# A change to a kernel

A Trainium2 kernel in raw Bass. Each change is traced through the code before it is run; then its result is given, and at the end why.

## The inputs

From the reference program:

~~~python
D_MODEL = 1024
BATCH = 1
SEQ = 512
DEPTH = 2
EXPAND = 2
E_WIDTH = EXPAND * D_MODEL
CONV_W = 3
CHUNK = 128
SG_HEADS = 8
SG_HEAD_DIM = E_WIDTH // SG_HEADS
N_MIXERS = 2
N_A = (DEPTH + 1) // 2
N_B = DEPTH // 2
EPS = 1e-6
kernel_name = "hybrid_shortconv_gmlp_adaln_encoder"
_drawn_inputs = setup_inputs
def setup_inputs(seed: int = 0) -> dict:
    key = jax.random.key(seed)
    ks = jax.random.split(key, 16)
    f32 = jnp.float32
    D, E = D_MODEL, E_WIDTH
    x = jax.random.normal(ks[0], (BATCH, SEQ, D), f32)
    c = jax.random.normal(ks[1], (BATCH, D), f32)
    norm_g = 1.0 + 0.05 * jax.random.normal(ks[2], (DEPTH, D), f32)
    w_mod = 0.2 * D ** -0.5 * jax.random.normal(ks[3], (DEPTH, D, 3 * D), f32)
    b_mod = 0.02 * jax.random.normal(ks[4], (DEPTH, 3 * D), f32)
    a_w_in = D ** -0.5 * jax.random.normal(ks[5], (N_A, D, 4 * E), f32)
    a_w_conv = CONV_W ** -0.5 * jax.random.normal(ks[6], (N_A, E, CONV_W), f32)
    a_w_out = E ** -0.5 * jax.random.normal(ks[7], (N_A, E, D), f32)
    b_w_in = D ** -0.5 * jax.random.normal(ks[8], (N_B, D, 3 * E), f32)
    b_ln_g = 1.0 + 0.05 * jax.random.normal(ks[9], (N_B, E), f32)
    b_ln_b = 0.02 * jax.random.normal(ks[10], (N_B, E), f32)
    b_w_s = CHUNK ** -0.5 * jax.random.normal(ks[11], (N_B, SG_HEADS, CHUNK, CHUNK), f32)
    b_b_s = 1.0 + 0.1 * jax.random.normal(ks[12], (N_B, SG_HEADS, CHUNK), f32)
    b_w_out = E ** -0.5 * jax.random.normal(ks[13], (N_B, E, D), f32)
    final_g = 1.0 + 0.05 * jax.random.normal(ks[14], (D,), f32)
    return {"x": x, "c": c, "norm_g": norm_g, "w_mod": w_mod, "b_mod": b_mod,
            "a_w_in": a_w_in, "a_w_conv": a_w_conv, "a_w_out": a_w_out,
            "b_w_in": b_w_in, "b_ln_g": b_ln_g, "b_ln_b": b_ln_b,
            "b_w_s": b_w_s, "b_b_s": b_b_s, "b_w_out": b_w_out,
            "final_g": final_g}
def setup_inputs(seed=0):
    import zlib
    import numpy as np
    out = dict(_drawn_inputs(seed))
    spreads = {}
    factors = {'norm_g': 5.288, 'b_mod': 3.064, 'b_ln_g': 45.952, 'b_ln_b': 189.746, 'b_b_s': 23.921}
    for name, (base, spread) in spreads.items():
        noise = np.random.default_rng([zlib.crc32(name.encode()), seed]).standard_normal(out[name].shape)
        drawn = base * np.exp(spread * noise) if base else spread * noise
        out[name] = __import__('jax').numpy.asarray(drawn.astype(out[name].dtype))
    for name, factor in factors.items():
        out[name] = (out[name] * factor).astype(out[name].dtype)
    return out
~~~

## The kernel

This version passes the check below. Parts that the changes do not touch are left out, as marked.

~~~python
from contextlib import ExitStack
import numpy as np
import concourse.bass as bass
from concourse import mybir
F32 = mybir.dt.float32
F32R = mybir.dt.float32r
ACT = mybir.ActivationFunctionType
ALU = mybir.AluOpType
P = 128
D = 1024
S = 512
E = 2048
KD = D // P
KE = E // P
NCH = S // P
HALF = S // 2
# ... lines 17 to 21 left out
SQUARES = KD + 2
# ... lines 23 to 42 left out
S_AT = [[q for q, what in enumerate(START_ORDER) if what == f"s{kp}"] for kp in range(4)]
# ... lines 44 to 56 left out
for _g, _names in enumerate(ORDER):
# ... lines 58 to 64 left out
for _g, _names in enumerate(ORDER_B):
    for _name in _names.split():
        NTH_B[0 if _name == "Q3" and (0, "Q3") not in NTH_B else _g, _name] = len(NTH_B) + 1
N_W = 3584
V_OPS = ("B11", "B21", "T1", "T2", "T3", "T4", "B22")
# ... lines 70 to 75 stand in the diff
             [(19, 0), (19, 1), (11, 0), (11, 1), (21, 0), (21, 1), (22, 0)],
             [(22, 1), (23, 0), (23, 1)]]
ACC_AT = {10: 0, 12: 1, 14: 2, 16: 3, 18: 4, 8: 5, 9: 6, 13: 7, 15: 8, 17: 9, 19: 0, 11: 1, 20: 6, 21: 5, 22: 2, 23: 3}
BY_FOLDS = [10, 12, 14, 16, 18]
# ... lines 80 to 84 left out
FOLD_AT = {g: at + n for groups, at, _ in FOLDS.values() for n, g in enumerate(groups)}
# ... lines 86 to 96 left out
C_LNB = C_LNG + KE
C_FG = C_LNB + KE
C_CONV = C_FG + KD
N_COL = C_CONV + 3 * KE
def build(nc, stream, xt, cols_d, wst_d, bs_d, out):
    ctx = ExitStack()
    with ctx:
        def sb(name, shape, dt=F32):
            return ctx.enter_context(nc.sbuf_tensor(name, shape, dt))
        def sem(name):
            return ctx.enter_context(nc.semaphore(name))
        base = (nc.sbuf_base + 31) // 32 * 32
        sb("arena", [P, 204 * 256])
        def at_kb(name, kb, shape, dt=F32):
            return nc.alloc_sbuf_tensor_at(name, shape, dt, offset=base + 1024 * kb)
        x_s = at_kb("x_s", 0, [P, KD, S])
        w_hi_s = at_kb("w_hi_s", 24, [P, RING, SLOT], F32R)
        w_lo_s = at_kb("w_lo_s", 40, [P, RING, SLOT], F32R)
        x_sq = at_kb("x_sq", 124, [P, KD, S])
        hf = at_kb("hf", 140, [P, KD, S])
        acc_s = at_kb("acc_s", 198, [P, 2, S])
# ... lines 118 to 122 left out
        s_hi = at_kb("s_hi", 92, [P, 4, 4, HALF], F32R)
        s_lo = at_kb("s_lo", 108, [P, 4, 4, HALF], F32R)
        s_f = at_kb("s_f", 108, [P, 4, 4, HALF])
        y32 = at_kb("y32", 124, [P, KE, S])
        raw_m = at_kb("raw_m", 172, [P, SLOT])
        zs = at_kb("zs", 188, [P, 2, S])
        pc = at_kb("pc", 192, [P, 2, 3, HALF])
        acc_a = at_kb("acc_a", 56, [P, 4, HALF])
        acc_b = at_kb("acc_b", 198, [P, 6, HALF])
        w_hi = at_kb("w_hi", 0, [P, RING, SLOT], F32R)
        w_lo = at_kb("w_lo", 16, [P, RING, SLOT], F32R)
        x = at_kb("x", 32, [P, KD, S])
        ws = at_kb("ws", 172, [P, 8, P])
        vn = at_kb("vn", 28, [P, 2, S])
        xv_hi = [at_kb(f"xv_hi{n}", kb, [P, 2048], F32R) for n, kb in enumerate((32, 0, 8))]
        xv_lo = [at_kb(f"xv_lo{n}", kb, [P, 2048], F32R) for n, kb in enumerate((40, 16, 24))]
        t1_v = at_kb("t1_v", 48, [P, 2048])
        pc1_v = at_kb("pc1_v", 198, [P, 2, S])
# ... lines 141 to 143 left out
        pc_b = at_kb("pc_b", 198, [P, 2, 3, HALF])
        x_b = at_kb("x_b", 0, [P, KD, S])
        w_hi_b = at_kb("w_hi_b", 28, [P, RING, SLOT], F32R)
        w_lo_b = at_kb("w_lo_b", 44, [P, RING, SLOT], F32R)
        y_hi = at_kb("y_hi", 92, [P, KE, S], F32R)
        y_lo = at_kb("y_lo", 124, [P, KE, S], F32R)
        raw_l = at_kb("raw_l", 60, [P, 4, SLOT])
        rs_bc = at_kb("rs_bc", 188, [P, 8 * P])
        bs_bc = at_kb("bs_bc", 192, [P, 8 * P])
        term = at_kb("term", 196, [P, 2, P])
        h_hi = at_kb("h_hi", 60, [P, KD, S], F32R)
        h_lo = at_kb("h_lo", 76, [P, KD, S], F32R)
        raw = at_kb("raw", 156, [P, RING, SLOT])
# ... lines 157 to 162 stand in the diff
        amp = sb("amp", [P, 2 * KD])
        variance = sb("variance", [P, NCH])
        rstd = sb("rstd", [P, NCH])
        ln_rstd = sb("ln_rstd", [P, NCH])
# ... lines 167 to 183 left out
        pp = [ctx.enter_context(nc.psum_tensor(f"pp{b}", [P, S], F32)) for b in range(4)]
        p_aux = ctx.enter_context(nc.psum_tensor("p_aux", [P, 4, S], F32))
        p_small, p_rstd = p_aux[:, 0, :], p_aux[:, 1, :]
        p_pair = [p_aux[:, 2 + u, :] for u in range(2)]
        rs_kept = nc.dram_tensor("rs_kept", (1, 8 * P), F32, kind="Internal").ap()
        even_kept = nc.dram_tensor("even_kept", (1, HALF * len(BY_FOLDS)), F32, kind="Internal").ap()
        gate_kept = nc.dram_tensor("gate_kept", (1, 10 * P), F32, kind="Internal").ap()
        x_kept = nc.dram_tensor("x_kept", (P, KD, S), F32, kind="Internal").ap()
        x_of = [x, x_b]
        bank_a_b, bank_b_b, bank_c_b = [p_pair[0], p_pair[1]], [pp[2], pp[0]], [pp[3], pp[1]]
        bank_a = [pp[0], p_pair[1]]
        bank_b = [pp[1], pp[2]]
        bank_c = [p_pair[0], pp[3]]
# ... lines 197 to 210 left out
        sq_ready = sem("sq_ready")
# ... lines 212 to 219 left out
        diag_ready, rstd_bc = sem("diag_ready"), sem("rstd_bc")
# ... lines 221 to 230 left out
        s_sum_b, s_hi_cut_b, s_cut_b = sem("s_sum_b"), sem("s_hi_cut_b"), sem("s_cut_b")
        t_sum_b, t_hi_cut_b, t_cut_b = sem("t_sum_b"), sem("t_hi_cut_b"), sem("t_cut_b")
        b11_hi_b, b11_cut_b, b2_in_b = sem("b11_hi_b"), sem("b11_cut_b"), [sem(f"b2_in_b{g}") for g in range(2)]
        neg_b, lo_begun_b = sem("neg_b"), sem("lo_begun_b")
# ... lines 235 to 240 stand in the diff
        t_sum, t_hi_cut, t_cut = sem("t_sum"), sem("t_hi_cut"), sem("t_cut")
        prod, copied, c_sum = sem("prod"), sem("copied"), sem("c_sum")
        conv_in, conv_mid, z_done, y_made, y_hi_cut = (sem(n) for n in ("conv_in", "conv_mid", "z_done", "y_made",
                                                                       "y_hi_cut"))
# ... lines 245 to 266 left out
        ALL = slice(0, S)
        halves = [slice(0, HALF), slice(HALF, S)]
# ... lines 269 to 289 left out
        def v_half(h):
            return slice(1024 * h, 1024 * (h + 1))
# ... lines 292 to 305 left out
        p_half = [p_rstd, p_pair[0]]
# ... lines 307 to 310 left out
        def _(sp):
            for k in range(4):
                sp.dma_start(x_s[:, 2 * k:2 * k + 2, :], xt[:, 2 * k:2 * k + 2, :]).then_inc(x_in[k], 16)
            for q, what in enumerate(START_ORDER[:Q_RING]):
# ... lines 315 to 435 left out
            def fetch_x(k):
                sp.dma_start(x_b[:, 2 * k:2 * k + 2, :], x_kept[:, 2 * k:2 * k + 2, :]).then_inc(x_back[k], 16)
# ... lines 438 to 445 left out
            for w in range(W_BOUT + 9, W_BOUT + 11):
                load_late(w)
            for w in range(W_BOUT + 11, W_END):
                load_late(w)
# ... lines 450 to 458 stand in the diff
            pool.memset(ident[:, :], 0.0).then_inc(consts, 1)
            pool.memset(ones[:, :], 1.0).then_inc(consts, 1)
            pool.wait_ge(consts, 2)
            pool.affine_select(out=ident[:, :], in_=ident[:, :], compare_op=ALU.not_equal, fill=1.0, base=0,
# ... lines 463 to 476 left out
            for k in range(N_RSQRT):
# ... lines 478 to 483 left out
                if k == 0:
                    for n, w in enumerate(BY_DMA):
# ... lines 486 to 549 left out
                if k == 0:
                    pool.wait_ge(rs_in, 16)
                    for n in range(7):
# ... lines 553 to 561 left out
                                           ).then_inc(even_row, 16)
                        else:
                            pool.wait_ge(even_row, 16)
                            pool.dma_start(mod_even[:, :], even_kept.rearrange("o (n p) -> p (o n)", p=P),
# ... lines 566 to 571 stand in the diff
                act.sem_inc(s, FREE)
            act.sem_inc(copied, OFF)
            act.sem_inc(copied_b, OFF)
            def cut_hi(w, slot, land, first=False, to=w_hi):
# ... lines 576 to 578 left out
                act.activation(to[:, slot[0], :], raw[:, slot[1], :], ACT.Copy).then_inc(hi_cut, 1)
            def cut_hi_start(w):
                slot, land = w_at(w)
                cut_hi(w, (w % 4, slot), land, first=w <= AHEAD, to=w_hi_s)
                if w in BY_DMA:
                    act.activation(w_lo_s[:, w % 4, :], raw[:, slot, :], ACT.Copy, scale=-1.0).then_inc(neg_w, 1)
# ... lines 585 to 588 left out
            def h_tiles(layer, done, tiles, at):
                for k in tiles:
                    act.wait_ge(h_scaled, done + k + 1)
                    if not layer:
                        for to, by in ((h_hi[:, k, at], h_hi_cut), (hf[:, k, at], h_made)):
                            act.activation(to, hf[:, k, at], ACT.Identity, scale=amp[:, k:k + 1],
                                           bias=mod[:, k:k + 1]).then_inc(by, 1)
                        continue
                    act.activation(staged(layer, k, at), staged(layer, k, at), ACT.Identity,
                                   scale=amp[:, KD * layer + k:KD * layer + k + 1],
                                   bias=mod[:, 3 * KD * layer + k:3 * KD * layer + k + 1]).then_inc(h_made, 1)
                    act.wait_ge(h_made, done + k + 1)
                    act.activation(h_hi[:, k, at], staged(layer, k, at), ACT.Copy).then_inc(h_hi_cut, 1)
            act.dma_start(cols[:, :], cols_d[:, :]).then_inc(cols_in, 16)
            act.wait_ge(cols_in, 16)
            act.activation(silu_c[:, :], cols[:, C_C:C_C + KD], ACT.Silu).then_inc(sc_ready, 1)
            for k in range(KD):
                act.wait_ge(x_in[k // 2], 16)
                act.activation(x_squared(k), x_s[:, k, :], ACT.Square).then_inc(sq_ready, 1)
            def begin_sum(kp):
# ... lines 609 to 611 left out
                act.activation(acc_s[:, kp % 2, :], raw_s[:, slot, 0:S], ACT.Copy,
                               scale=silu_c[:, 0:1]).then_inc(acc_begun, 1)
            for kp, before, after in ((0, [0], [2]), (1, [1], []), (2, [3, 5], [4, 6]), (3, [], [7])):
                if kp == 0:
# ... lines 616 to 618 left out
                    for st in range(2):
                        ins = act.activation(work[:, 0, P * st:P * (st + 1)], ident[:, :], ACT.Copy,
                                             scale=rstd[:, st:st + 1])
# ... lines 622 to 636 left out
            def cut_b11(i, g, first=False):
# ... lines 638 to 643 left out
                act.activation(hi, b11, ACT.Copy).then_inc(b11_hi, 1)
            def hi_b2(i, g, first=False):
# ... lines 646 to 649 left out
                act.activation(wh[par][:, B_2:B_11], raw[:, 2 * par + 1, :], ACT.Copy)
            def neg_b2(i, g):
                par = g % 2
                act.activation(wl[par][:, B_2:B_11], raw[:, 2 * par + 1, :], ACT.Copy, scale=-1.0).then_inc(neg, 1)
            def hi_t(i, g, n, first=False):
# ... lines 655 to 657 left out
                at = slice(1024 * n, 1024 * (n + 1))
                act.activation(wh[g % 2][:, at], wt[g % 2][:, at], ACT.Copy).then_inc(t_hi_cut, 1)
            def copy_p(i, g, n, early=False):
# ... lines 661 to 663 left out
                act.activation(pc[:, g % 2, (0, 2, 1)[n], :], bank_a[g % 2][:, 0:HALF], ACT.Copy).then_inc(copied, 1)
            def hi_s(n):
                act.wait_ge(s_sum, (1, 2, 4, 3)[n])
                act.activation(s_hi[:, n, :, :], s_f[:, n, :, :], ACT.Copy).then_inc(s_hi_cut, 1)
            def conv_centre(i, u):
# ... lines 669 to 671 left out
                act.activation(work[:, u, :], tmp[:, 2 + u, :], ACT.Copy,
                               scale=cols[:, bass.ds(2 * i + (C_CONV + KE + u), 1)]).then_inc(conv_mid, 1)
            def silu_z(i, u):
                act.wait_ge(c_sum, of_pair(i, 2, 3, OFF + 2 + u))
                act.activation(zs[:, u, :], zs[:, u, :], ACT.Silu, scale=(1.0, -1.0)[u]).then_inc(z_done, 1)
            hi_s(0)
            hi_s(1)
            for u in range(2):
                act.wait_ge(blocks, FREE + 9)
                act.activation(tmp[:, 2 + u, :], pp[u][:, :], ACT.Copy).then_inc(cg_ready, 1)
# ... lines 682 to 686 left out
            for u in range(2):
                act.wait_ge(xh_used, u + 1)
                act.activation(work[:, u, :], tmp[:, 2 + u, :], ACT.Copy,
                               scale=cols[:, C_CONV + KE + u:C_CONV + KE + u + 1]).then_inc(conv_first, 1)
            hi_s(2)
            for u in range(2):
                act.wait_ge(blocks, FREE + 10 + u + 1)
                act.activation(tmp[:, u, :], p_pair[u][:, :], ACT.Silu).then_inc(sz_ready, 1)
# ... lines 695 to 736 left out
            def cut_hi_first(w):
                act.wait_ge(landed[w % 4], 16 * (w // 4 + 15))
                act.wait_ge(prod, made(PAIRS - 1, 2, "Q3"))
                act.activation(w_hi[:, w % 4, :], raw[:, w % 4, :], ACT.Copy).then_inc(hi_cut, 1)
            def y_high(n, name):
                act.wait_ge(prod, made(PAIRS - 1, 3, name))
                act.wait_ge(y_made, n + 1)
                act.activation(y_hi[:, 2 * n:2 * n + 2, :], y32[:, 2 * n:2 * n + 2, :], ACT.Copy).then_inc(y_hi_cut, 1)
# ... lines 745 to 772 left out
            def fold_move(j, s):
# ... lines 774 to 779 left out
                act.activation(dst[0:PH], src[PH:P, :, 0:P], ACT.Copy)
                act.activation(dst[PH:P], src[0:PH, :, P:2 * P], ACT.Copy).then_inc(fold_moved, 1)
            def square_x(layer, j):
                for u in range(2):
                    act.wait_ge(x_updated, 2 * j + (X_STEPS * layer + FREE + u + 2))
                    act.wait_ge(sq_added, 2 * j + (SQ_START + SQ_STEPS * layer + 1))
                    act.activation(tmp[:, 2 + u, :], x_of[layer][:, bass.ds(2 * j + u, 1), :] if not isinstance(j, int)
                                   else x_of[layer][:, 2 * j + u, :], ACT.Square).then_inc(sq_ready, 1)
            def square_half(layer, half):
                for u in range(2):
# ... lines 790 to 792 left out
                    act.activation(work[:, 1, HALF * u:HALF * (u + 1)], x_of[layer][:, 6 + u, halves[half]],
                                   ACT.Square).then_inc(sq_ready, 1)
# ... lines 795 to 807 left out
            h_tiles(1, KD, [0, 1], halves[0])
            cut_hi_late(last, 3)
            h_tiles(1, KD, [2, 3, 4], halves[0])
            square_half(0, 1)
            h_tiles(1, KD, [5], halves[0])
            cut_hi_late(W_BV // 4, 0)
            h_tiles(1, KD, [6, 7], halves[0])
            h_tiles(1, 2 * KD, range(6), halves[1])
            cut_hi_late(W_BV // 4, 1)
            h_tiles(1, 2 * KD, [6, 7], halves[1])
# ... lines 818 to 828 left out
            def hi_s_b(n):
                act.wait_ge(s_sum_b, (1, 2, 4, 3)[n])
                act.activation(s_hi[:, n, :, :], s_f[:, n, :, :], ACT.Copy).then_inc(s_hi_cut_b, 1)
# ... lines 832 to 836 left out
            def cut_b11_b(i, g):
# ... lines 838 to 840 left out
                act.activation(wh_b[g][:, B_11:N_W].rearrange("p (k e) -> p k e", e=P), r[:, :, 0, :],
                               ACT.Copy).then_inc(b11_hi_b, 1)
            def hi_b2_b(i, g):
                act.wait_ge(landed[2 * g + 1], landed_b(i))
                free_b(i, g, "Q3")
                act.activation(wh_b[g][:, B_2:B_11], raw[:, 2 * g + 1, :], ACT.Copy)
            def neg_b2_b(g):
                act.activation(wl_b[g][:, B_2:B_11], raw[:, 2 * g + 1, :], ACT.Copy, scale=-1.0).then_inc(neg_b, 1)
            def hi_t_b(i, g, n):
                act.wait_ge(t_sum_b, of_b(i, g, 3, (1, 3)[n]))
                free_b(i, g, "Q4")
                at = slice(1024 * n, 1024 * (n + 1))
                act.activation(wh_b[g][:, at], wt_b[g][:, at], ACT.Copy).then_inc(t_hi_cut_b, 1)
            def copy_p_b(i, g, n):
                act.wait_ge(prod_b, made_b(i, g, ("Q1", "Q6", "Q7")[n]))
                act.wait_ge(c_sum_b, of_b(i, g, 3, OFF - 3))
                act.activation(pc_b[:, g, (0, 2, 1)[n], :], bank_a_b[g][:, 0:HALF], ACT.Copy).then_inc(copied_b, 1)
            def gelu_u(i):
                for u in range(2):
                    act.wait_ge(c_sum_b, of_b(i, 0, 3, OFF + 2 + u))
                    act.activation(tmp[:, 2 + u, :], tmp[:, 2 + u, :], ACT.Gelu, scale=(1.0, -1.0)[u]).then_inc(u_done, 1)
            def silu_z_b(i):
                for u in range(2):
                    act.wait_ge(c_sum_b, of_b(i, 1, 3, OFF + 2 + u))
                    act.activation(tmp[:, u, :], tmp[:, u, :], ACT.Silu, scale=(1.0, -1.0)[u]).then_inc(z_done_b, 1)
            def v_high(n, h):
                act.activation(xv_hi[V_SPACE[n]][:, v_half(h)], v_raw(V_OPS[n])[:, v_half(h)], ACT.Copy).then_inc(v_hi, 1)
            def v_both(n):
                for h in range(2):
                    act.activation(xv_lo[V_SPACE[n]][:, v_half(h)], v_raw(V_OPS[n])[:, v_half(h)], ACT.Copy,
                                   scale=-1.0).then_inc(v_neg, 1)
                for h in range(2):
                    v_high(n, h)
            def copy_v(e, n):
                act.wait_ge(v_prod, V_NTH[("Q1", "Q7", "Q6")[n], e])
                act.activation(pc_v(e, n), p_aux[:, e, :], ACT.Copy).then_inc(v_copied, 1)
            def gelu_v(nth, c, st):
                act.wait_ge(v_sum, nth)
                act.activation(v_out(c, st), v_out(c, st), ACT.Gelu, scale=(1.0, -1.0)[c - 2]).then_inc(v_gelu, 1)
# ... lines 880 to 958 left out
            def cut_hi_first_b(w):
                act.wait_ge(landed[w % 4], 16 * (w // 4 + 15 + UZ_SLOTS // 4))
                act.wait_ge(prod_b, made_b(PAIRS - 1, 1, "Q5"))
                act.activation(w_hi_b[:, w % 4, :], raw[:, w % 4, :], ACT.Copy).then_inc(hi_cut, 1)
            def y_high_b(n, name):
                act.wait_ge(prod_b, made_b(PAIRS - 1, 1, name))
                act.wait_ge(y_made_b, n + 1)
                act.activation(y_hi[:, 2 * n:2 * n + 2, :], y32[:, 2 * n:2 * n + 2, :], ACT.Copy).then_inc(y_hi_cut, 1)
# ... lines 967 to 979 left out
            silu_z_b(last)
            for n in range(6, PAIRS):
                y_high_b(n, "Q3")
            for j in range(DPAIRS - 1):
# ... lines 984 to 995 stand in the diff
                pe.sem_inc(s, FREE)
            def unit(out, stationary, rhs_hi, rhs_lo, kts, first, last, beside=None):
                for n, kt in enumerate(kts):
                    hi, lo = stationary(n)
# ... lines 1000 to 1032 left out
            def half_sums(layer, half):
                pe.wait_ge(sq_added, SQ_START + SQ_STEPS * layer + 1 + 6 + half + 1)
                for st in range(2):
                    pe.matmul(p_half[half][:, st:st + 1], ssum[:, HALF * half + P * st:HALF * half + P * (st + 1)],
                              ones[:, 0:1], start=st == 0, stop=False, skip_group_check=True)
                pe.wait_ge(sq_ready, KD + SQUARES * layer + 6 + 2 * half + 2)
                for st in range(2):
                    mm = pe.matmul(p_half[half][:, st:st + 1], work[:, 1, HALF + P * st:HALF + P * (st + 1)],
                                   ones[:, 0:1], start=False, stop=True, skip_group_check=True)
                mm.then_inc(stat_sum, 1)
            def broadcast(out, n, at):
                pe.wait_ge(diag_ready, n)
                pe.matmul(out, ones[:, :], work[:, 0, at], start=True, stop=True).then_inc(rstd_bc, 1)
# ... lines 1046 to 1051 left out
            def direct_columns(kp, j):
                slot, land = s_at(kp, j)
                pe.wait_ge(ms_in[slot], land)
                for n in range(2):
                    for t in range(4):
                        mm = pe.matmul(p_small[:, WIDE_AT + WIDE * t:WIDE_AT + WIDE * (t + 1)],
                                       raw_s[:, slot, S * n + P * t:S * n + P * (t + 1)], silu_w[:, 2 * j + n, :],
# ... lines 1059 to 1070 left out
            broadcast(p_rstd[:, :], 2, ALL)
# ... lines 1072 to 1075 left out
            for kp in range(4):
                w = (0, 1, 3, 4)[kp]
                pe.wait_ge(hi_cut, CUT_ORDER.index(w) + 1)
                def part(b, u, n, stationary, moving, start, stop):
                    at = slice(S * n + P * (2 * b + u), S * n + P * (2 * b + u + 1))
# ... lines 1081 to 1101 left out
                for u in range(2):
                    for n in range(2):
                        k = 2 * kp + n
                        at = slice(256 * (k % 4) + P * u, 256 * (k % 4) + P * (u + 1))
                        mm = unit(p_pair[u][:, :], lambda _: (w_hi_s[:, w % 4, at], w_lo_s[:, w % 4, at]),
# ... lines 1107 to 1125 left out
            def own(t, kh):
                return [lambda k, a=a: a[:, 4 * kh + k, halves[t]] for a in (h_hi, h_lo)]
# ... lines 1128 to 1130 left out
            left, right = halves
# ... lines 1132 to 1201 left out
            def last_out_product(layer, w0):
                for half in range(2):
                    for s in range(4):
                        out_slot(layer, w0, DPAIRS - 1, s)
                        for u in range(2):
                            if s == 0:
                                pe.wait_ge(x_updated, X_STEPS * layer + FREE + 4 + 2 * half + u)
                            mm = unit(pp[last_bank(layer, half) + u][:, 0:HALF], weights(s, u, out_ring[layer]), rows(y_hi, halves[half]),
                                      rows(y_lo, halves[half]), range(4 * s, 4 * s + 4), s == 0, s == 3)
# ... lines 1211 to 1216 left out
                            if half == 1 and s == 1 and u == 1:
                                broadcast(p_half[0][:, 0:HALF], 2 * layer + 3, slice(0, HALF))
# ... lines 1219 to 1226 left out
            def v_tile(st, s, n):
                kt = 2 * s + n
                left_hi, left_lo = (a[:, kt, P * st:P * (st + 1)] for a in (h_hi, h_lo))
                right_hi, right_lo = (a[:, s, S * n:S * (n + 1)] for a in (w_hi, w_lo))
# ... lines 1231 to 1233 left out
            for half in range(2):
# ... lines 1235 to 1238 left out
                for s in range(4):
# ... lines 1240 to 1248 left out
                    if half == 0 and s == 2:
                        broadcast(p_half[1][:, 0:HALF], 4, slice(HALF, S))
# ... lines 1251 to 1261 left out
            def v_product(out, n, e, left, fresh):
                space = V_SPACE[n]
                pe.wait_ge(v_hi, 2 * n + 2)
                tokens = slice(P * e, P * (e + 1))
                for k in range(4):
                    moving = xv_hi[space][:, S * k:S * (k + 1)]
# ... lines 1268 to 1274 left out
                for k in range(4):
                    mm = pe.matmul(out, left[0](k)[:, tokens], xv_lo[space][:, S * k:S * (k + 1)], start=False, stop=k == 3,
# ... lines 1277 to 1325 left out
            def mix(i):
                pe.wait_ge(sv_used, 2 * i + 2)
                pe.wait_ge(vn_cut, 4 * i + 4)
                for u in range(2):
                    for n in range(NCH):
                        at = slice(P * n, P * (n + 1))
# ... lines 1332 to 1355 left out
                    pe.wait_ge(c_sum_b, OFF + 3 * 2 * PAIRS)
                out_product(1, W_BOUT, j)
            last_out_product(1, W_BOUT)
            half_sums(1, 1)
# ... lines 1360 to 1365 stand in the diff
                dve.sem_inc(s, FREE)
            dve.sem_inc(x_updated, 1)
            dve.sem_inc(c_sum, OFF)
            dve.sem_inc(c_sum_b, OFF)
            at = [0]
# ... lines 1371 to 1395 left out
            def start_tile(kp, kt):
                (slot, land), n = s_at(kp, kt // 2), kt % 2
                a, w = acc_s[:, kp % 2, :], raw_s[:, slot, S * n:S * (n + 1)]
                if n == 0:
                    dve.wait_ge(ms_in[slot], land)
                if kt > 2 * S_DIRECT[kp]:
                    dve.wait_ge(*start_at)
                    ins = dve.scalar_tensor_tensor(out=a, in0=w, scalar=silu_c[:, kt:kt + 1], in1=a,
                                                   op0=ALU.mult, op1=ALU.add)
                else:
                    ins = dve.tensor_scalar(a, w, silu_c[:, kt:kt + 1], None, ALU.mult)
# ... lines 1407 to 1414 left out
            def mod_half(src, landed_at, group, half, n, wait_acc=None):
# ... lines 1416 to 1421 left out
                for k in range(4):
                    kt = 4 * half + k
                    w = src[:, HALF * k:HALF * (k + 1)]
                    if kt == 0:
                        ins = dve.tensor_scalar(a, w, silu_c[:, kt:kt + 1], None, ALU.mult)
                    else:
                        if k:
                            after(at[0])
                        ins = dve.scalar_tensor_tensor(out=a, in0=w, scalar=silu_c[:, kt:kt + 1], in1=a,
                                                       op0=ALU.mult, op1=ALU.add)
# ... lines 1432 to 1446 left out
            def add_squares(layer, ready, n, src, where):
                dve.wait_ge(sq_ready, ready + (KD + SQUARES * layer))
                dve.wait_ge(sq_added, n + (SQ_START + SQ_STEPS * layer))
                dve.tensor_tensor(ssum[:, where], ssum[:, where], src, ALU.add).then_inc(sq_added, 1)
            def rsqrt(k, src, scale, n):
                dve.tensor_scalar(variance[:, 0:n], src, scale, EPS, ALU.mult, ALU.add).then_inc(var_ready, 1)
            def diagonals(k, n, first, each=False):
                dve.wait_ge(power_ready, k)
                for st in range(n):
                    ins = dve.tensor_scalar(work[:, 0, P * (first + st):P * (first + st + 1)], ident[:, :],
                                            rstd[:, st:st + 1], None, ALU.mult)
# ... lines 1458 to 1463 left out
            def scale_pair(kp, scale, where, layer=1):
                for k in (2 * kp, 2 * kp + 1):
                    scale_tile(k, scale, where, layer)
            def scale_tile(k, scale, where, layer):
                dve.tensor_tensor(staged(layer, k, where), (x if layer else x_s)[:, k, where], scale,
                                  ALU.mult).then_inc(h_scaled, 1)
# ... lines 1470 to 1480 left out
            for k in range(1, KD):
                dve.wait_ge(sq_ready, k + 1)
# ... lines 1483 to 1491 left out
            for st in range(2, 4):
                ins = dve.tensor_scalar(work[:, 0, P * st:P * (st + 1)], ident[:, :], rstd[:, st:st + 1], None,
                                        ALU.mult)
            ins.then_inc(diag_ready, 1)
            start_tiles(0, 7)
            def start_amp(kp):
# ... lines 1498 to 1501 left out
                step(dve.scalar_tensor_tensor(out=amp[:, k:k + 2], in0=small_pair(kp, 0), scalar=1.0,
                                              in1=cols[:, C_BMOD + KD + k:C_BMOD + KD + k + 2],
                                              op0=ALU.add, op1=ALU.add))
                m = step(dve.tensor_tensor(mod[:, k:k + 2], small_pair(kp, 2),
                                           cols[:, C_BMOD + k:C_BMOD + k + 2], ALU.add))
                after(m)
                dve.tensor_tensor(amp[:, k:k + 2], amp[:, k:k + 2], cols[:, C_NORM + k:C_NORM + k + 2],
                                  ALU.mult).then_inc(amp_ready, 1)
# ... lines 1510 to 1512 left out
            dve.wait_ge(rstd_bc, 1)
# ... lines 1514 to 1544 left out
            def h_part(t, kh):
                return hf[:, 4 * kh:4 * kh + 4, halves[t]]
            def s_sum_at(n):
# ... lines 1548 to 1553 left out
                else:
                    dve.wait_ge(s_sum, (n + 1) // 2)
                    ins = dve.scalar_tensor_tensor(out=out, in0=s_f[:, n // 2, :, :], scalar=-1.0,
                                                   in1=h_part(0, n // 2), op0=ALU.mult, op1=ALU.subtract)
# ... lines 1558 to 1582 left out
            def t_low(i, g, n):
                par, part = g % 2, slice(1024 * n, 1024 * (n + 1))
# ... lines 1585 to 1588 left out
            def c_second(g, part, add):
                out, c = gates[g % 4][:, 1, part], bank_c[g % 2][:, 0:HALF]
                if g % 4 == 1:
                    ins = dve.scalar_tensor_tensor(out=out, in0=c, scalar=-1.0, in1=add, op0=ALU.mult,
# ... lines 1593 to 1596 left out
            def c_22(i, g):
                dve.wait_ge(prod, made(i, g, "Q5"))
                dve.wait_ge(copied, of_pair(i, g, 3, OFF + 3))
                c_second(g, halves[1], pc[:, g % 2, 1, :])
# ... lines 1601 to 1604 left out
            def c_12(i, g):
                dve.wait_ge(prod, made(i, g, "Q3"))
                c_second(g, halves[0], pc[:, g % 2, 2, :])
            def conv_input(i):
                dve.wait_ge(c_sum, of_pair(i, 1, 3, OFF + 3))
                dve.tensor_tensor(tmp[:, 2:4, :], tmp[:, 2:4, :], tmp[:, 0:2, :], ALU.mult).then_inc(conv_in, 1)
            def conv_tap(i, u, t, n=None):
                w = cols[:, bass.ds(2 * i + (C_CONV + KE * t + u), 1)]
                if n is not None:
                    after(n)
                to, fro = ((1, S), (0, S - 1)) if t == 0 else ((0, S - 1), (1, S))
                return step(dve.scalar_tensor_tensor(out=work[:, u, to[0]:to[1]], in0=tmp[:, 2 + u, fro[0]:fro[1]],
                                                     scalar=w, in1=work[:, u, to[0]:to[1]],
                                                     op0=ALU.mult, op1=ALU.add))
# ... lines 1619 to 1621 left out
            def silu_mul(i, n):
                dve.wait_ge(z_done, 2 * i)
                after(n)
                step(dve.tensor_tensor(work[:, :, :], work[:, :, :], zs[:, :, :], ALU.mult))
            def make_y(i, n):
                after(n)
                dve.wait_ge(c_sum, of_pair(i, 3, 3, OFF + 3))
                dve.tensor_tensor(y32[:, bass.ds(2 * i, 2), :], work[:, :, :], tmp[:, 0:2, :],
                                  ALU.mult).then_inc(y_made, 1)
# ... lines 1631 to 1638 left out
            for u in range(2):
                dve.wait_ge(cg_ready, u + 1)
                dve.wait_ge(blocks, FREE + 10)
                dve.tensor_tensor(tmp[:, 2 + u, :], tmp[:, 2 + u, :], pp[2 + u][:, :],
                                  ALU.mult).then_inc(xh_used, 1)
# ... lines 1644 to 1656 left out
            for u in range(2):
                after(n[u])
                dve.wait_ge(sz_ready, u + 1)
                n[u] = step(dve.tensor_tensor(work[:, u, :], work[:, u, :], tmp[:, u, :], ALU.mult))
            for u in range(2):
                after(n[u])
                dve.wait_ge(blocks, FREE + 14 + u + 1)
                ins = dve.tensor_tensor(y32[:, u, :], work[:, u, :], pp[2 + u][:, :], ALU.mult)
# ... lines 1665 to 1735 left out
            def update_x(layer, j):
                for u in range(2):
# ... lines 1738 to 1740 left out
                    dve.scalar_tensor_tensor(out=xa, in0=pp[out_bank(layer, j) + u][:, :], scalar=gate(layer, 2 * j + u), in1=xa,
                                             op0=ALU.mult, op1=ALU.add).then_inc(x_updated, 1)
                for u in range(2):
                    add_squares(layer, 2 * j + (u + 1), 2 * j + (u + 1), tmp[:, 2 + u, :], ALL)
            def update_half(layer, half):
                w = (W_AOUT, W_BOUT)[layer]
                for u in range(2):
# ... lines 1748 to 1752 left out
                    dve.scalar_tensor_tensor(out=xa, in0=pp[last_bank(layer, half) + u][:, 0:HALF],
                                             scalar=gate(layer, 6 + u), in1=xa,
                                             op0=ALU.mult, op1=ALU.add).then_inc(x_updated, 1)
# ... lines 1756 to 1777 left out
            def add_odd(used, nth):
                dve.wait_ge(acc_used, used)
                dve.tensor_tensor(every_other(mod, 2 * KD + 6), every_other(p_small, 6),
                                  every_other(cols, C_BMOD + 2 * KD + 6), ALU.add).then_inc(mod_read, 1)
                dve.wait_ge(mod_read, nth)
            def add_gates():
                dve.wait_ge(gate_in, 16)
                for to, at, width in ((0, 8, 2), (2, 6, 2), (4, 0, 4)):
                    col = 5 * KD + to
                    n = step(dve.tensor_tensor(mod[:, col:col + width], mod_gate[:, at:at + width],
                                               cols[:, C_BMOD + col:C_BMOD + col + width], ALU.add))
                after(n)
            def add_bias(col, src, used, nth):
                dve.wait_ge(acc_used, used)
                dve.tensor_tensor(mod[:, col:col + src[1] - src[0]], p_small[:, src[0]:src[1]],
                                  cols[:, C_BMOD + col:C_BMOD + col + src[1] - src[0]], ALU.add).then_inc(mod_read, 1)
# ... lines 1794 to 1814 left out
            step(dve.scalar_tensor_tensor(
                out=amp[:, KD:2 * KD], in0=mod[:, 4 * KD:5 * KD], scalar=1.0,
                in1=cols[:, C_NORM + KD:C_NORM + 2 * KD], op0=ALU.add, op1=ALU.mult))
# ... lines 1818 to 1826 left out
            dve.wait_ge(rstd_bc, 2)
            half0, half1 = (p_half[half][:, 0:HALF] for half in range(2))
            scale_pair(0, half0, halves[0])
            scale_pair(1, half0, halves[0])
            cut_h_pair(KD, 0, halves[0])
            dve.wait_ge(h_cut, KD + 2)
            scale_pair(2, half0, halves[0])
            cut_lo_late(n, 3)
            cut_h_pair(KD, 1, halves[0])
            update_half(0, 1)
            dve.wait_ge(h_cut, KD + 4)
            scale_pair(3, half0, halves[0])
            add_half(0, 1)
            cut_h_pair(KD, 2, halves[0])
# ... lines 1841 to 1843 left out
            cut_h_pair(KD, 3, halves[0])
            dve.wait_ge(rstd_bc, 3)
            scale_pair(0, half1, halves[1])
            scale_pair(1, half1, halves[1])
            for kp in range(4):
                cut_h_pair(2 * KD, kp, halves[1])
                if kp < 2:
                    dve.wait_ge(h_cut, 2 * KD + 2 * kp + 2)
                    scale_pair(kp + 2, half1, halves[1])
# ... lines 1853 to 1860 left out
            def s_part(n, k):
                def part(a, t, kh):
                    return f32(a[:, 4 * kh:4 * kh + 4, halves[t]])
                out, low = s_f[:, n, :, :], work.rearrange("p a (k e) -> p (a k) e", e=HALF)
# ... lines 1865 to 1872 left out
                else:
                    if k == 0:
                        dve.wait_ge(s_sum_b, (n + 1) // 2)
                        step(dve.scalar_tensor_tensor(out=out, in0=s_f[:, n // 2, :, :], scalar=-1.0,
                                                      in1=part(h_hi, 0, n // 2),
                                                      op0=ALU.mult, op1=ALU.subtract))
# ... lines 1879 to 1905 left out
            def t_low_b(i, g, n):
                part = slice(1024 * n, 1024 * (n + 1))
# ... lines 1908 to 1911 left out
            def c_22_b(i, g):
                dve.wait_ge(prod_b, made_b(i, g, "Q5"))
                dve.wait_ge(copied_b, of_b(i, g, 3, OFF + 3))
                dve.tensor_tensor(gates_b[g][:, 1, halves[1]], bank_c_b[g][:, 0:HALF], pc_b[:, g, 1, :],
# ... lines 1916 to 1920 left out
            def c_12_b(i, g):
                dve.wait_ge(prod_b, made_b(i, g, "Q3"))
                dve.tensor_tensor(gates_b[g][:, 1, halves[0]], bank_c_b[g][:, 0:HALF], pc_b[:, g, 2, :],
# ... lines 1924 to 1964 left out
            v_low_at(2, slice(0, 2048))
# ... lines 1966 to 2015 left out
            def normalise(i):
                dve.wait_ge(sv_done, 2 * i + FREE)
                for st in range(NCH):
                    at_st = slice(P * st, P * (st + 1))
                    src = y32[:, 2 * i:2 * i + 2, at_st] if isinstance(i, int) else y32[:, bass.ds(2 * i, 2), at_st]
                    dve.tensor_scalar(vn[:, :, at_st], src, mv[:, st, 0:1], ln_rstd[:, st:st + 1], ALU.subtract,
                                      ALU.mult).then_inc(vn_cut, 1)
            def mixed(i):
                n = []
                for u in range(2):
                    n.append(step(dve.scalar_tensor_tensor(
                        out=term[:, u, :], in0=rs_bc[:, bass.ds(P * i, P)],
                        scalar=cols[:, bass.ds(2 * i + (C_LNB + u), 1)], in1=bs_bc[:, bass.ds(P * i, P)],
                        op0=ALU.mult, op1=ALU.add)))
                if not isinstance(i, int) or i > 0:
                    dve.wait_ge(y_made_b, i)
                for u in range(2):
# ... lines 2033 to 2035 left out
                    dve.scalar_tensor_tensor(out=work[:, u, :].rearrange("p (b e) -> p b e", e=P),
                                             in0=p_aux[:, u, :].rearrange("p (b e) -> p b e", e=P),
                                             scalar=cols[:, bass.ds(2 * i + (C_LNG + u), 1)], in1=tb,
                                             op0=ALU.mult, op1=ALU.add).then_inc(sv_used, 1)
            def times_u(i):
                dve.wait_ge(sv_used, 2 * i + 4)
                dve.wait_ge(u_done, 2 * i + 2)
                step(dve.tensor_tensor(work[:, :, :], work[:, :, :], tmp[:, 2:4, :], ALU.mult))
            def times_z(i, n):
# ... lines 2045 to 2047 left out
                dve.tensor_tensor(out, work[:, :, :], tmp[:, 0:2, :], ALU.mult).then_inc(y_made_b, 1)
# ... lines 2049 to 2114 left out
            cut_lo_late(W_BOUT // 4 + DPAIRS - 1, 0, 1)
            dve.wait_ge(x_back[3], 16)
            for half in range(2):
                update_half(1, half)
# ... lines 2119 to 2125 stand in the diff
                                             op1=ALU.mult).then_inc(out_ready, 1)
def _slot(w, row, col, n_tiles, width):
    part = w[row:row + n_tiles * P, col:col + width].reshape(n_tiles, P, width)
    return part.transpose(1, 0, 2).reshape(P, n_tiles * width)
def _stream(w_mod, a_in, a_out, b_in, b_out):
# ... lines 2131 to 2151 left out
    def from_order(order, i, base):
        for n, what in enumerate(order):
# ... lines 2154 to 2165 left out
def kernel(x, c, norm_g, w_mod, b_mod, a_w_in, a_w_conv, a_w_out, b_w_in, b_ln_g, b_ln_b, b_w_s, b_b_s, b_w_out,
# ... lines 2167 to 2173 left out
    arrays = {
        "stream": _stream(a["w_mod"], a["a_w_in"][0], a["a_w_out"][0], a["b_w_in"][0], a["b_w_out"][0]),
        "xt": np.ascontiguousarray(a["x"][0].T.reshape(KD, P, S).transpose(1, 0, 2)),
        "cols": np.ascontiguousarray(np.concatenate([r.reshape(-1, P) for r in rows]).T),
# ... lines 2178 to 2182 left out
    out = nc.dram_tensor("out_t", (P, KD, S), F32, kind="ExternalOutput").ap()
    build(nc, *args, out)
    r = run_bass_kernel_spmd(nc, [{f"in_{n}": v for n, v in arrays.items()}], core_ids=[0])
    return np.ascontiguousarray(r.results[0]["out_t"].transpose(2, 1, 0).reshape(1, S, D))
~~~

## The check

Each version is built for the chip and then run in the instruction-level simulator with its race detector on. The run must end, and the outputs must be finite and agree with the reference within bounds. A version can fail by a data race, a semaphore race, a deadlock, NaN or inf, wrong values, a read of memory that it has not written, or a refusal by the build. The simulator fills memory that was never written with NaN and refuses most reads of bytes that still belong to an earlier tile. The race detector takes semaphore waits and drains, with what follows from them, as order. Queue order serves between TensorE's matmuls and transposes, except in the row-tile case below; on another engine it does not order a compute instruction's write after an earlier compute instruction's read, whatever the distance. It also counts as data races, when nothing orders them, two engines on one PSUM bank and 32-partition quadrant, reads included; two matmuls from different row tiles of one tiling mode into one bank and quadrant; and two Pool instructions in which different Q7 cores both read or both write the same 16 partitions, the cores being counted from each operand's start partition. A wait on an engine's compute instruction covers its earlier compute instructions. Most reads of SBUF or PSUM bytes last written under another tensor's name are refused, padding included.

## Change 1, to the kernel above

~~~diff
--- before.py
+++ after.py
@@ -70,6 +70,8 @@
 V_SPACE = (0, 1, 2, 0, 1, 2, 1)
 V_BY_DMA = (0, 1, 3, 4, 5)
 V_NTH = {(name, e): 2 * n + e + 1 for n, name in enumerate("Q1 Q2 Q5 Q6 Q7 Q4 Q3".split()) for e in range(2)}
+END_POOL = (4, 5)
+END_DVE = (0, 1, 2, 3, 6, 7)
 LOOP_MODS = {1: 10, 2: 12, 3: 14, 4: 16, 5: 18, 6: 8, 7: 9}
 AOUT_MODS = [[(13, 0), (13, 1)],
              [(15, 0), (15, 1), (17, 0), (17, 1), (20, 0), (20, 1)],
@@ -157,6 +159,7 @@
         tmp = at_kb("tmp", 176, [P, 4, S])
         work = at_kb("work", 184, [P, 2, S])
         ssum = at_kb("ssum", 196, [P, S])
+        rstd_end = at_kb("rstd_end", 60, [P, HALF])
         cols = sb("cols", [P, N_COL])
         silu_c = sb("silu_c", [P, KD])
         mod = sb("mod", [P, 6 * KD])
@@ -235,6 +238,7 @@
         prod_b, copied_b, c_sum_b = sem("prod_b"), sem("copied_b"), sem("c_sum_b")
         out_ready, out_sent = sem("out_ready"), sem("out_sent")
         dve_step = sem("dve_step")
+        end_weighed, end_copied, end_ready = sem("end_weighed"), sem("end_copied"), sem("end_ready")
         s_sum, s_hi_cut, s_cut = sem("s_sum"), sem("s_hi_cut"), sem("s_cut")
         neg, lo_begun = sem("neg"), sem("lo_begun")
         b11_hi, b11_cut, b2_in = sem("b11_hi"), sem("b11_cut"), [sem(f"b2_in{par}") for par in range(2)]
@@ -450,9 +454,11 @@
             for n in range(DPAIRS):
                 sp.wait_ge(out_ready, 2 * n + 2)
                 sp.dma_start(out[:, 2 * n:2 * n + 2, halves[0]], x_b[:, 2 * n:2 * n + 2, halves[0]]).then_inc(out_sent, 16)
-            for k in range(0, KD, 2):
-                sp.wait_ge(out_ready, KD + k + 1)
-                sp.dma_start(out[:, k, halves[1]], x_b[:, k, halves[1]]).then_inc(out_sent, 16)
+            for n in range(0, len(END_DVE), 2):
+                sp.wait_ge(out_ready, KD + n + 1)
+                sp.dma_start(out[:, END_DVE[n], halves[1]], x_b[:, END_DVE[n], halves[1]]).then_inc(out_sent, 16)
+            sp.wait_ge(end_ready, 1)
+            sp.dma_start(out[:, END_POOL[0], halves[1]], x_b[:, END_POOL[0], halves[1]]).then_inc(out_sent, 16)
             sp.wait_ge(out_sent, 16 * (DPAIRS + KD))
         @block.gpsimd
         def _(pool):
@@ -566,6 +572,10 @@
                                            allow_slow_non_contiguous=True).then_inc(even_in, 16)
                     pool.wait_ge(rs_folded, 16 * 7)
                     pool.dma_start(rs_kept, rs_bc[0:1, :]).then_inc(rs_row, 16)
+            pool.wait_ge(end_weighed, len(END_POOL))
+            pool.wait_ge(end_copied, 1)
+            for n, k in enumerate(END_POOL):
+                pool.tensor_tensor(x_b[:, k, halves[1]], x_b[:, k, halves[1]], rstd_end[:, :], ALU.mult).then_inc(end_ready, 1)
         @block.scalar
         def _(act):
             for s in free_at_start["act"]:
@@ -984,12 +994,21 @@
                 for s in range(4):
                     cut_hi_late(j + W_BOUT // 4, s, 1)
                 square_x(1, j)
+                for k in range(2 * j, 2 * j + 2):
+                    if k in END_POOL:
+                        act.wait_ge(sq_ready, KD + SQUARES + k + 1)
+                        act.activation(x_b[:, k, halves[1]], x_b[:, k, halves[1]], ACT.Copy,
+                                       scale=cols[:, C_FG + k:C_FG + k + 1]).then_inc(end_weighed, 1)
             cut_hi_late(W_BOUT // 4 + DPAIRS - 1, 0, 1)
             square_half(1, 0)
             square_half(1, 1)
-            for k in range(1, KD, 2):
-                act.wait_ge(out_ready, KD + k + 1)
-                act.dma_start(out[:, k, halves[1]], x_b[:, k, halves[1]]).then_inc(out_sent, 16)
+            act.wait_ge(rstd_bc, 7)
+            act.activation(rstd_end[:, :], p_pair[1][:, 0:HALF], ACT.Copy).then_inc(end_copied, 1)
+            for n in range(1, len(END_DVE), 2):
+                act.wait_ge(out_ready, KD + n + 1)
+                act.dma_start(out[:, END_DVE[n], halves[1]], x_b[:, END_DVE[n], halves[1]]).then_inc(out_sent, 16)
+            act.wait_ge(end_ready, 2)
+            act.dma_start(out[:, END_POOL[1], halves[1]], x_b[:, END_POOL[1], halves[1]]).then_inc(out_sent, 16)
         @block.tensor
         def _(pe):
             for s in free_at_start["pe"]:
@@ -1360,6 +1379,7 @@
             keep_clock(WARM_END)
             for st in range(2):
                 broadcast(p_half[1][:, P * st:P * (st + 1)], 6 + st, slice(HALF + P * st, HALF + P * (st + 1)))
+            broadcast(p_pair[1][:, 0:HALF], 7, slice(HALF, S))
         @block.vector
         def _(dve):
             for s in free_at_start["dve"]:
@@ -2119,7 +2139,7 @@
                 start_rstd(5 + half, half)
                 diagonals(5 + half, 2, 2 * half, each=half == 1)
                 dve.wait_ge(rstd_bc, (4, 6)[half])
-                for k in range(KD):
+                for k in range(KD) if half == 0 else END_DVE:
                     xa = x_b[:, k, halves[half]]
                     dve.scalar_tensor_tensor(out=xa, in0=xa, scalar=cols[:, C_FG + k:C_FG + k + 1],
                                              in1=p_half[half][:, 0:HALF], op0=ALU.mult,
~~~

### Trace

1. The hunks, in order.
- Constants `END_POOL = (4, 5)` and `END_DVE = (0, 1, 2, 3, 6, 7)`.
- New SBUF name `rstd_end`, `[P, HALF]` fp32 at KB 60.
- New semaphores `end_weighed`, `end_copied`, `end_ready`.
- SP: second-half stores of tiles 0, 2, 6 after `out_ready`, and tile 4 after `end_ready` 1.
- Pool: waits for `end_weighed` 2 and `end_copied` 1, then multiplies `x_b[:, k, halves[1]]` by `rstd_end` for k = 4, 5.
- ACT: scales `x_b[:, k, halves[1]]` in place by `C_FG + k` after `square_x(1, j)`; waits for `rstd_bc` 7; copies `p_pair[1][:, 0:HALF]` to `rstd_end`; stores tiles 1, 3, 7 and 5.
- PE: one more `broadcast`, into `p_pair[1][:, 0:HALF]`.
- DVE: the second-half final scaling runs over `END_DVE` only.

2. Counts of `out_ready` and `out_sent`. DVE increments 8 times for half 0, then 9..14 for tiles 0, 1, 2, 3, 6, 7. SP runs n = 0, 2, 4 and waits for 9, 11, 13, storing tiles 0, 2, 6. ACT runs n = 1, 3, 5 and waits for 10, 12, 14, storing tiles 1, 3, 7. Each value is the increment of the tile stored. The final wait is `16 * (DPAIRS + KD)`; the first-half loop covers 8 tiles in pairs, so DPAIRS = 4 and 12 stores are expected. SP issues 4 + 3 + 1 and ACT 3 + 1, which is 12.

3. Is `rstd_bc` 7 reached, and by which matmul? The broadcasts in PE order are: `p_rstd` (1), layer 0 half 0 (2), `p_half[1]` inside the v loop (3), layer 1 half 0 (4), the two end broadcasts (5, 6), the new one (7). These agree with the printed waits `rstd_bc` 1, 2, 3 and `(4, 6)[half]`. The value 7 is therefore the new matmul's own completion, and ACT reads its bank after it.

4. The moving operand of the new broadcast is `work[:, 0, 256:512]` after `pe.wait_ge(diag_ready, 7)`. The two end broadcasts wait for 6 and 7 and read columns 256:384 and 384:512, written by `diagonals(6, 2, 2, each=True)`. At 7 both diagonals are written. The product `ones` times the two diagonal blocks gives the rstd of tokens 256..511 on every partition, the same values that DVE takes from `p_half[1]`. Output `[128, 256]` fp32 fits one bank, with `start=True, stop=True`.

5. Does the new matmul share a bank with another engine? `p_aux` is `[P, 4, S]` fp32, 2 KiB a row, so `p_half[0]` is row 1, `p_half[1] = p_pair[0]` is row 2 and `p_pair[1]` is row 3. At the end DVE reads rows 1 and 2, ACT reads row 3. The Trainium skill, page "PSUM — Partial Sum Buffer", states that different banks run clean and that the guard goes by bank and quadrant. Earlier readers of row 3 in layer 1 are `copy_p_b` on ACT (`bank_a_b[1]`) and possibly the DVE combinations. PE has since waited on `sq_ready` in `half_sums(1, 1)`, raised by ACT's later `square_half`, and on `diag_ready` 7, raised by DVE's last diagonal. A wait on a compute instruction covers that engine's earlier compute instructions, so the write follows all those reads. `last_out_product` writes `pp[...]`, not `p_aux`. No collision arises here.

6. The in-place scaling on ACT: is the write ordered after the Square that reads the tile? The loop runs j = 0, 1, 2; only j = 2 gives k = 4, 5 in `END_POOL`. The start raises `sq_ready` to KD = 8. `add_squares` waits for `ready + KD + SQUARES * layer`, so layer 1 starts from 8 + 10 = 18; layer 0 makes 6 full squares and 4 half squares, which is 10 and matches `SQUARES`. The Square of tile k raises the count to 18 + k + 1. The new waits are 23 and 24, exactly the completions of the Squares of tiles 4 and 5. The write after read on ACT is closed by that wait.

7. Other users of tiles 4 and 5 at that point. The DVE write in `update_x(1, 2)` is ordered before the Square by `act.wait_ge(x_updated, ...)`, and so before the scaling. The statistics come from `tmp[:, 2 + u, :]`, squared before the scaling, so the norm sees unscaled values. `update_half` touches tiles 6 and 7. DVE's half-0 pass and the SP stores of half 0 touch columns 0:256, disjoint from 256:512. DVE's half-1 pass skips 4 and 5. The ACT neighbour `cut_hi_late` writes the weight ring, which for `w_hi_b` starts at KB 28, above the 16 KB of `x_b`. The lines of `cut_hi_late` are left out.

8. Who held the bytes of `rstd_end`? It spans KB 60 to 61, shared with `h_hi` and slot 0 of `raw_l` (KB 60 to 64, since `raw` at 156 to 172 with four slots gives 4 KB a slot). The lines that use `raw_l` are left out. On what is printed: `h_hi` is read by PE products and DVE sums that precede the out product. If `raw_l` serves the late weights, it is filled by DMA and cut by ACT and DVE, and PE consumes those cuts in `last_out_product`. All of that lies before the seventh broadcast in PE order, and DVE's cuts lie before `diag_ready` 7. `act.wait_ge(rstd_bc, 7)` therefore orders the write after them, ACT's own earlier reads included, by way of `sq_ready`, `half_sums` and `rstd_bc`. The copy writes all `[128, 256]` elements under the new name before Pool reads them after `end_copied` 1. With rings of 16 KB, `w_lo_b` ends at 44 + 16 = 60 and does not reach the new bytes.

9. The two Pool instructions. All operands are in SBUF, fp32, shape `[128, 256]`; the PSUM source goes through ACT, which may read it. Both instructions read `rstd_end`. Can different Q7 cores meet on the same 16 partitions? The Trainium skill, page "GPSIMD Engine Reference", states that core k serves partitions 16k to 16k+15 and warns of reads across cores between consecutive instructions. Every operand here starts at partition 0 and covers 128, so each group of 16 stays with one core. The second instruction reads nothing that the first writes: tile 5 against tile 4. The reads of `x_b` follow `end_weighed` 2.

10. `end_ready` has one producer: 1 is tile 4, stored by SP; 2 is tile 5, stored by ACT. Each store waits for its own tile's increment. `end_weighed` and `end_copied` each have ACT as the only producer.

11. Can the waits form a cycle? ACT waits for `rstd_bc` 7 after `square_half(1, 1)`. The chain to 7 runs `half_sums(1, 1)`, `start_rstd`, the Pool step of the `N_RSQRT` loop, `diagonals`, the broadcasts. It needs from ACT only the squares already issued. The new Pool waits stand after that loop, so `power_ready` is not held behind them. `end_copied` precedes ACT's wait on `end_ready`. The chain has an end.

12. Values. Tiles 4 and 5 get (x · g) · rstd, the order of DVE's `op0=ALU.mult, op1=ALU.mult`, with a per-partition `scale` on an `ACT.Copy` as `conv_centre` uses. Space: `rstd_end` lies inside the arena; three semaphores are added, and the total cannot be formed from the printed lines.

13. Weighing. No printed line leads to a fault. The riskiest new accesses are the write of `rstd_end` over KB 60 and the matmul into row 3 of `p_aux`; `act.wait_ge(rstd_bc, 7)` closes the first, and `pe.wait_ge(diag_ready, n)` with the `sq_ready` wait in `half_sums` closes the second. The in-place scaling is closed by `act.wait_ge(sq_ready, KD + SQUARES + k + 1)`. The remaining doubt lies in the unprinted use of `raw_l` and the semaphore total. The forecast is a pass.

Verdict before the run: it passes the check (chance of passing: 82 in 100).

### Result

The version passed the check. It also gave the right result on a Trainium2 chip.

## Why change 1 passed

A near version failed with a data race:

~~~text
PsumBankConflict: PSUM bank conflict (core 0): Activation READ(p_aux) and the earlier DVE READ(p_aux) both use PSUM bank 6, partitions 0-31, and nothing orders them: the earlier instruction is DVE instruction #950 and engine Activation is only synchronized with DVE instructions through #944.
[cut]
~~~

From that version to this one:

~~~diff
--- before.py
+++ after.py
@@ -458,4 +458,6 @@
                 sp.wait_ge(out_ready, KD + n + 1)
                 sp.dma_start(out[:, END_DVE[n], halves[1]], x_b[:, END_DVE[n], halves[1]]).then_inc(out_sent, 16)
+            sp.wait_ge(end_ready, 1)
+            sp.dma_start(out[:, END_POOL[0], halves[1]], x_b[:, END_POOL[0], halves[1]]).then_inc(out_sent, 16)
             sp.wait_ge(out_sent, 16 * (DPAIRS + KD))
         @block.gpsimd
@@ -575,7 +577,4 @@
             for n, k in enumerate(END_POOL):
                 pool.tensor_tensor(x_b[:, k, halves[1]], x_b[:, k, halves[1]], rstd_end[:, :], ALU.mult).then_inc(end_ready, 1)
-            for n, k in enumerate(END_POOL):
-                pool.wait_ge(end_ready, n + 1)
-                pool.dma_start(out[:, k, halves[1]], x_b[:, k, halves[1]]).then_inc(out_sent, 16)
         @block.scalar
         def _(act):
@@ -1004,9 +1003,11 @@
             square_half(1, 0)
             square_half(1, 1)
-            act.wait_ge(rstd_bc, 6)
-            act.activation(rstd_end[:, :], p_half[1][:, 0:HALF], ACT.Copy).then_inc(end_copied, 1)
+            act.wait_ge(rstd_bc, 7)
+            act.activation(rstd_end[:, :], p_pair[1][:, 0:HALF], ACT.Copy).then_inc(end_copied, 1)
             for n in range(1, len(END_DVE), 2):
                 act.wait_ge(out_ready, KD + n + 1)
                 act.dma_start(out[:, END_DVE[n], halves[1]], x_b[:, END_DVE[n], halves[1]]).then_inc(out_sent, 16)
+            act.wait_ge(end_ready, 2)
+            act.dma_start(out[:, END_POOL[1], halves[1]], x_b[:, END_POOL[1], halves[1]]).then_inc(out_sent, 16)
         @block.tensor
         def _(pe):
@@ -1379,4 +1380,5 @@
             for st in range(2):
                 broadcast(p_half[1][:, P * st:P * (st + 1)], 6 + st, slice(HALF + P * st, HALF + P * (st + 1)))
+            broadcast(p_pair[1][:, 0:HALF], 7, slice(HALF, S))
         @block.vector
         def _(dve):
~~~

The weak place is how the second-half rstd reaches Pool. Pool cannot read PSUM, so ACT copies it into `rstd_end`, at the time DVE's final loop reads `p_half[half][:, 0:HALF]` after `dve.wait_ge(rstd_bc, (4, 6)[half])`.

The near version copied from `p_half[1][:, 0:HALF]` after `act.wait_ge(rstd_bc, 6)`. Both engines were released by the same count and neither waited on the other. The message names an Activation read and a DVE read of `p_aux` in bank 6, with ACT synchronized only through #944 and the earlier read at #950. That read is likely one of DVE's `END_DVE` scalings; bank 6 fits row 2 of `p_aux` if the four `pp` banks come first.

The rule stands in the check's statement and in the Trainium skill, page "PSUM — Partial Sum Buffer": two engines on one bank and quadrant collide, reads against reads included, with wrong data possible. The message agrees. No chip run of the near version is shown.

The passing version adds `broadcast(p_pair[1][:, 0:HALF], 7, slice(HALF, S))`, a second copy in row 3, the next 2 KiB bank, and ACT reads only that. `act.wait_ge(rstd_bc, 7)` orders the copy after that matmul; 6 would be met by the broadcast before it. DVE's reads of `p_half[1]` stand unchanged and are safe because ACT reads a different bank during them.

The trace in hindsight. One sentence of step 5 is false: `last_out_product` does write `p_aux`, since it also issues `broadcast(p_half[0][:, 0:HALF], 2 * layer + 3, slice(0, HALF))` into row 1. That broadcast does not touch row 3, so the step's conclusion stands. Step 5 decided it: DVE reads rows 1 and 2 of `p_aux`, ACT reads row 3. Step 3 tied `rstd_bc` 7 to the new matmul, and step 6 recounts to 8 + 10 + 4 + 1 = 23 and 24. Step 13 ranked the write of `rstd_end` and the matmul as riskiest, whereas the near run points to ACT's read beside DVE's reads.

Steps 4, 7, 8 and 11 rested partly on left-out lines: `each=True` in `diagonals`, `cut_hi_late`, the use of `raw_l`, and the `N_RSQRT` loop. The pass settles both open doubts for the check: the reuse of KB 60 raised no race, and three more semaphores built.

To carry over. When a change adds a second engine's read of a PSUM result, work out the bank of each operand and check whether both readers are released by the same semaphore value; two reads of one bank and quadrant need an order between them or separate banks.
